# Hybrid gated-convolution and delta-rule layer with post-norm feed-forward block

A Trainium2 kernel in Tile, and a series of changes to it. Each change is traced through the code, then its result is given.

The kernel walks a list of weight blocks: SyncE loads each block into a `raw` tile, ScalarE and VectorE split it into a high and a low float32r part, and TensorE multiplies both parts with split activations into a PSUM accumulator. When a group's last block is done, `matmuls` queues the group's evacuation functions for the following steps with `at`. A generator, `side`, interleaves the delta-rule work of `gdn` for two groups of four heads, and `sample` runs beside it from the list `aux` to update the per-sequence states in `S0`. Early constants and `wbar` live inside `ao0`, the first tile of tag `ao`, so that space passes to later tiles once they have been read. Tile derives the waits from the reads and writes in traced order and passes a slot on only after its old holder's accesses.

## The inputs

The reference program's inputs, by name, type and shape:

~~~text
x_prompt: float32 [1, 256, 2048]
x_sample: float32 [8, 4, 2048]
state_conv_a: float32 [1, 8, 2, 1024]
state_gdn_conv: float32 [1, 8, 3, 3072]
state_gdn: float32 [1, 8, 8, 128, 128]
w_in: float32 [1, 2048, 11280]
conv_a_w: float32 [1, 3, 1024]
gdn_conv_w: float32 [1, 4, 3072]
a_log: float32 [1, 8]
dt_bias: float32 [1, 8]
gdn_norm_w: float32 [1, 128]
w_a_out: float32 [1, 1024, 2048]
w_b_out: float32 [1, 1024, 2048]
w_o: float32 [1, 2048, 2048]
ln1_g: float32 [1, 2048]
ln1_b: float32 [1, 2048]
w_up: float32 [1, 2048, 8192]
w_down: float32 [1, 8192, 2048]
ln2_g: float32 [1, 2048]
ln2_b: float32 [1, 2048]
~~~

## The kernel

This version passes the check below. Parts that the changes do not touch are left out, as marked.

~~~python
from contextlib import ExitStack
import numpy as np
import concourse.bass as bass
import concourse.tile as tile
from concourse import mybir
from concourse._compat import with_exitstack
F32 = mybir.dt.float32
F32R = mybir.dt.float32r
I32 = mybir.dt.int32
AF = mybir.ActivationFunctionType
ALU = mybir.AluOpType
PSUM = bass.MemoryType.PSUM
P = 128
D = 2048
NP_ = 256
NS = 32
NT = NP_ + NS
NX = NT + 2
KT = D // P
H = 8
DFF = 8192
ALPHA = 2.0 ** 0.25
LN_EPS = 1e-5
NORM_EPS = 1e-6
INV_D = 1.0 / D
C_GB, C_GC, C_H, C_Q, C_K, C_V, C_Z, C_BA, C_MA, C_MB = (
    0, 1024, 2048, 3072, 4096, 5120, 6144, 7168, 7184, 9232)
GW = 256
KB = 4
AHEAD = 3
def _constants():
# ... lines 32 to 36 left out
    f["lrem"] = (k > m) & (k // 64 == m // 64)
    f["ones"] = np.ones((P, P))
    f["hm"] = k // 64 == m // 64
    i = np.arange(64)[None, :]
    f["lc"] = (k % 64) <= i
    f["mbias"] = np.where((k % 64) <= i, 0.0, -1e30)
    f["mask8"] = (k % 64) // 8 == i // 8
    f["i8"] = k % 8 == np.arange(8)[None, :]
    f["i8u"] = k % 8 < np.arange(8)[None, :]
    f["bo8"] = k // 8 == m // 8
    ks = k - 96
    mt = m % 32
    inb = (ks >= 0) & (ks // 4 == mt // 4)
    f["lcums"] = inb & (ks <= mt)
    f["lrems"] = inb & (ks > mt)
    f["lsp"] = ks == mt
    same = k // 4 == m // 4
    f["l4"] = same & (k <= m)
    f["mbias4"] = np.where(same & (k <= m), 0.0, -1e30)
    f["mask1s"] = same & (k % 2 == 0) & (m == k + 1)
    f["sel"] = (k // 32) == (np.arange(8)[None, :] % 4)
    f["bm3"] = (ks >= 0) & (ks // 4 == np.arange(8)[None, :])
    f["bmask"] = (k % 32) // 4 == np.arange(8)[None, :]
    f["hmask"] = (k // 64) == np.arange(2)[None, :]
    offs, cols, o = {}, [], 0
    f["quart"] = (k % 32 == m % 32) * 0.25
    f["rowhi"] = np.isin(k, (0, 2, 3)) * 1.0
    f["rowlo"] = np.isin(k, (1, 4)) * 1.0
    early = ("lcum", "lrem", "lcums", "lrems", "lsp", "bm3", "hmask")
    late = ("quart", "rowhi", "rowlo")
    for n, a in [(n, a) for n, a in f.items() if n not in early + late] + [(n, f[n]) for n in early + late]:
        if n in (early[0], late[0]):
            offs["early" if n == early[0] else "late"] = o
        a = np.broadcast_to(np.asarray(a, np.float32), (P, a.shape[1]))
        offs[n] = (o, o + a.shape[1])
        o += a.shape[1]
        cols.append(a)
    fm = np.ascontiguousarray(np.concatenate(cols, 1), dtype=np.float32)
    g = {}
# ... lines 76 to 80 left out
    for n, a in g.items():
        io[n] = (o, o + a.shape[1])
        o += a.shape[1]
        cols.append(np.asarray(a, np.int32))
    im = np.ascontiguousarray(np.concatenate(cols, 1), dtype=np.int32)
    return fm, offs, im, io
CF, CF_AT, CI, CI_AT = _constants()
@with_exitstack
def hybrid_kernel(ctx: ExitStack, tc: tile.TileContext, A):
    nc = tc.nc
    ctx.enter_context(tc.manual_schedule())
    def pool(name, bufs=1, **kw):
        return ctx.enter_context(tc.tile_pool(name=name, bufs=bufs, **kw))
# ... lines 94 to 99 left out
    counter = [0]
    def nm(s):
        counter[0] += 1
        return f"{s}{counter[0]}"
    def gtile():
        n = nm("g")
        return gp.tile([P, 512], F32, tag="g", name=n)
    def bc(ap, n):
        sh = list(ap.shape)
        return ap.unsqueeze(len(sh)).to_broadcast(sh + [n])
    def bmid(ap, n):
        sh = list(ap.shape)
        return ap.unsqueeze(1).to_broadcast([sh[0], n] + sh[1:])
    act, dve, pe, gps, sp = nc.scalar, nc.vector, nc.tensor, nc.gpsimd, nc.sync
    def tt(out, a, b, op):
        dve.tensor_tensor(out=out, in0=a, in1=b, op=op)
    def stt(out, a, s, b, o0, o1):
        dve.scalar_tensor_tensor(out=out, in0=a, scalar=s, in1=b, op0=o0, op1=o1)
    MUL, ADD, SUB, MIN, MAX = ALU.mult, ALU.add, ALU.subtract, ALU.min, ALU.max
    w_in = A["w_in"][0]
    blocks = []
    def add_group(W, col0, row0, nk, acts, evac, width=NT):
        gi = dict(W=W, col0=col0, acts=acts, evac=evac, width=width)
        for j in range(nk // KB):
            blocks.append((gi, row0 + j * KB * P, j * KB, j == 0, j == nk // KB - 1))
# ... lines 125 to 127 left out
    def at(i, f):
        due.setdefault(i, []).append(f)
    def load(i):
        if i >= len(blocks):
            return
        gi, r0, k0, _, _ = blocks[i]
        t = wp.tile([P, KB, GW], F32, tag="raw", name=nm("raw"))
        sp.dma_start(t, gi["W"][r0:r0 + KB * P, gi["col0"]:gi["col0"] + GW]
                     .rearrange("(k p) c -> p k c", p=P))
        raw[i] = t
    def split_hi(i, step=KB):
        if i < len(blocks):
            his[i] = wp.tile([P, KB, GW], F32R, tag="hi", name=nm("hi"))
            for k in range(0, KB, step):
                act.copy(his[i][:, k:k + step], raw[i][:, k:k + step])
    def split_lo(i, step=KB):
        if i < len(blocks):
            los[i] = wp.tile([P, KB, GW], F32R, tag="lo", name=nm("lo"))
            r = raw.pop(i)
            for k in range(0, KB, step):
                tt(los[i][:, k:k + step], r[:, k:k + step], his[i][:, k:k + step], SUB)
    def matmuls(i):
        gi, r0, k0, first, last = blocks[i]
        if first:
            gi["ps"] = acp.tile([P, 2, 512], F32, tag="acc", name=nm("acc"))
# ... lines 153 to 156 left out
        for k in range(KB):
            for t in range(2):
# ... lines 159 to 165 left out
                pe.matmul(o, wh, xl_, start=False, stop=False)
                pe.matmul(o, wl, xh_, start=False, stop=en)
                if fill:
                    fill.pop(0)()
        if last:
            for n, f in enumerate(gi["evac"]):
                at(i + 1 + n, lambda f=f: f(ps))
    NE, NL = CF_AT["early"], CF_AT["late"]
    cf = cp.tile([P, NE], F32, name="cf")
    ci = cp.tile([P, CI.shape[1]], I32, name="ci")
    ao0 = ap_.tile([P, 2, H, NT], F32, tag="ao", name="ao0").rearrange("p a h t -> p (a h t)")
    cfe = ao0[:, 0:NL - NE]
    ph = {}
    def cst(n):
        a, b = CF_AT[n]
        if a >= NL:
            return ph["late"][:, a - NL:b - NL]
        return cf[:, a:b] if a < NE else cfe[:, a - NE:b - NE]
    def msk(n):
        a, b = CI_AT[n]
        return ci[:, a:b]
    ident = cst("ident")
    ones = cst("ones")
    xh = xp.tile([P, KT, NT], F32R, tag="XH", name="xh")
    xl = xp.tile([P, KT, NT], F32R, tag="XL", name="xl")
    hw = cp.tile([P, 24, 28], F32, name="hw")
    hwa = cp.tile([P, 8, 19], F32, name="hwa")
    lnp = cp.tile([P, 33], F32, name="lnp")
    wbar = ao0[:, 1024:1024 + 16 * KT].rearrange("p (k c) -> p k c", c=16)
    arow = cp.tile([P, 2, 8], F32, name="arow")
    epsc = cp.tile([P, 3], F32, name="epsc")
    stB = cp.tile([P, 24, 27], F32, name="stB")
    stA = cp.tile([P, 8, 18], F32, name="stA")
    gd = {}
    acts_x = lambda: (xh, xl)
    hooks = {}
    def conv_evac(sec, G, p):
        def piece(t):
# ... lines 204 to 206 left out
            def f(ps):
                gpool = gd["pool"]
                w1 = gpool.tile([P, 640], F32, tag="w1", name=nm("w1"), bufs=2)
                pad, cv = w1[:, 0:320], w1[:, 320:640]
                tl["cv"] = cv
                sm = pad[:, 259:315].rearrange("p (b s) -> p b s", s=7)
                gps.memset(pad[:, 0:3], 0.0)
                gps.tensor_copy(sm[:, :, 0:3], hw[:, ti, 0:24].rearrange("p (b j) -> p b j", j=3))
                act.copy(pad[:, 3:259], ps[:, t, 0:NP_])
                act.copy(sm[:, :, 3:7], ps[:, t, NP_:NT].rearrange("p (b s) -> p b s", s=4))
                c = cv[:, 0:312]
                dve.tensor_scalar(out=c, in0=pad[:, 0:312], scalar1=hw[:, ti, 24:25], scalar2=None, op0=MUL)
                for j in range(1, 4):
                    stt(c, pad[:, j:j + 312], hw[:, ti, 24 + j:25 + j], c, MUL, ADD)
                gps.tensor_copy(stB[:, ti, :].rearrange("p (g j) -> p g j", j=3),
                                pad[:, 256:319].rearrange("p (g s) -> p g s", s=7)[:, :, 0:3])
            def f2(ps):
                cv = tl["cv"]
                cs = cv[:, 259:315].rearrange("p (b s) -> p b s", s=7)[:, :, 0:4]
                if sec == 2:
                    act.activation(gd["v", G][:, hh // 2, :, hh % 2, :],
                                   cv[:, 0:NP_].rearrange("p (c x) -> p c x", c=4), AF.Silu)
                    act.activation(gd["vs", G][:, hh], cs, AF.Silu)
                else:
                    side_ = hh % 2 if sec == 1 else 1 - hh % 2
                    act.activation(gd["kq", G][:, hh, :, side_, :],
                                   cv[:, 0:NP_].rearrange("p (c x) -> p c x", c=4), AF.Silu)
                    act.activation(gd["kqs", G][:, 1 - sec, hh], cs, AF.Silu)
            return f, f2
        (a0, a1), (b0, b1) = piece(0), piece(1)
        def last(ps):
            a1(ps)
            b1(ps)
# ... lines 240 to 247 left out
    def h_evac(p):
        def f(ps):
            hs = gd["pool"].tile([P, 2, NT], F32, tag="hs", name=nm("hs"))
            act.copy(hs, ps[:, :, 0:NT])
            gd["hs"] = hs
        return [f]
    def gc_evac(p):
        def f(ps):
            pool_ = gd["pool"]
            pc, cc = (pool_.tile([P, 640], F32, tag="w1", name=nm("w1"), bufs=2).rearrange("p (t c) -> p t c", t=2)
# ... lines 258 to 267 left out
        def f2(ps):
            pc, cc = gd["pc"], gd["cc"]
            for t in range(2):
                ti = 2 * p + t
                c = cc[:, t, 0:304]
                dve.tensor_scalar(out=c, in0=pc[:, t, 0:304], scalar1=hwa[:, ti, 16:17], scalar2=None, op0=MUL)
                for j in range(1, 3):
                    stt(c, pc[:, t, j:j + 304], hwa[:, ti, 16 + j:17 + j], c, MUL, ADD)
                gps.tensor_copy(stA[:, ti, :].rearrange("p (g j) -> p g j", j=2),
                                pc[:, t, 256:310].rearrange("p (g s) -> p g s", s=6)[:, :, 0:2])
        return [f, f2]
    def gb_evac(p):
        def f(ps):
            cc = gd["cc"]
            tt(gd["ao"][:, 0, 2 * p:2 * p + 2, 0:NP_], ps[:, :, 0:NP_], cc[:, :, 0:NP_], MUL)
            for t in range(2):
                tt(gd["ao"][:, 0, 2 * p + t, NP_:NT].rearrange("p (b s) -> p b s", s=4),
                   ps[:, t, NP_:NT].rearrange("p (b s) -> p b s", s=4),
                   cc[:, t, 258:306].rearrange("p (b s) -> p b s", s=6)[:, :, 0:4], MUL)
        return [f]
# ... lines 288 to 292 left out
    def z_evac(p):
        def f(ps):
            sz = gd["pool"].tile([P, 2, NT], F32, tag="hs", name=nm("sz"))
            act.activation(sz, ps[:, :, 0:NT], AF.Silu)
            o = gd["ao"][:, 1, 2 * p:2 * p + 2, :]
            stt(o, sz, lnp[:, 32:33], o, MUL, MUL)
        return [f]
# ... lines 300 to 303 left out
    def sig_evac(ps):
        sg = ph["pool"].tile([P, 2, NT], F32, tag="sg", name=nm("sg"), bufs=2)
        act.activation(sg, ps[:, :, 0:NT], AF.Sigmoid)
        ph["sg"] = sg
    def ya_evac(p):
        def f(ps):
            tt(ph["mg"][:, 2 * p:2 * p + 2, :], ps[:, :, 0:NT], ph["sg"], MUL)
        return [f]
    def yb_evac(p):
        def f(ps):
            if p == 0:
                ph["mh"] = ph["pool"].tile([P, KT, NT], F32R, tag="R1", name="mh")
                ph["ml"] = ph["pool"].tile([P, KT, NT], F32R, tag="R2", name="ml")
            s = slice(2 * p, 2 * p + 2)
            t = ph["pool"].tile([P, 2, NT], F32, tag="yt", name=nm("yt"), bufs=2)
            tt(t, ps[:, :, 0:NT], ph["sg"], MUL)
            tt(t, t, ph["mg"][:, s, :], ADD)
            act.copy(ph["mh"][:, s, :], t)
            tt(ph["ml"][:, s, :], t, ph["mh"][:, s, :], SUB)
        return [f]
    for p in range(8):
        add_group(w_in, C_MA + GW * p, 0, KT, acts_x, [sig_evac])
        add_group(A["w_a_out"][0], GW * p, 0, 8, lambda: (ph["ah"], ph["al"]), ya_evac(p))
    for p in range(8):
        add_group(w_in, C_MB + GW * p, 0, KT, acts_x, [sig_evac])
        add_group(A["w_b_out"][0], GW * p, 0, 8, lambda: (ph["oh"], ph["ol"]), yb_evac(p))
    def wo_evac(p):
        q = slice(2 * p, 2 * p + 2)
        def resid(ps):
            pl = ph["pool"]
            if p == 0:
                ph["dl"] = pl.tile([P, KT, NX], F32R, tag="R3", name="dl")
                ph["dh"] = pl.tile([P, KT, NX], F32R, tag="R4", name="dh")
                t = ap_.tile([P, 2, H, NT], F32, tag="ao", name="lns").rearrange("p a h t -> p (a h) t")
                ph["qa"], ph["da"], ph["c"] = t[:, 0:2], t[:, 2:4], t[:, 4]
                ph["ln"] = [t[:, 5 + u] for u in range(4)]
                dh, dl = ph["dh"], ph["dl"]
                gbc = lnp[:, 0:32].rearrange("p (a k) -> p k a", a=2)
                act.copy(dh[:, :, NT:NX], gbc)
                tt(dl[:, :, NT:NX], gbc, dh[:, :, NT:NX], SUB)
            ph["s"] = pl.tile([P, 2, NT], F32, tag="yt", name=nm("s"), bufs=2)
            dd = ph["s"]
            stt(dd, xh[:, q, :], ALPHA, ps[:, :, 0:NT], MUL, ADD)
            stt(dd, xl[:, q, :], ALPHA, dd, MUL, ADD)
            if p:
                tt(dd, dd, bmid(ph["c"], 2), SUB)
        def shift(ps):
            cps = gtile()
            dd = ph["s"]
            pe.matmul(cps[:, 0:NT], ones, dd[:, 0, :], start=True, stop=False)
            pe.matmul(cps[:, 0:NT], ones, dd[:, 1, :], start=False, stop=True)
            act.mul(ph["c"], cps[:, 0:NT], 1.0 / 256)
            tt(dd, dd, bmid(ph["c"], 2), SUB)
        def scaled(ps):
            dd, qa, da = ph["s"], ph["qa"], ph["da"]
            sd = ph["pool"].tile([P, 2, NT], F32, tag="sg", name=nm("sd"), bufs=2)
            for u in range(2):
                k = 2 * p + u
                dve.tensor_scalar(out=sd[:, u, :], in0=dd[:, u, :], scalar1=lnp[:, k:k + 1], scalar2=None, op0=MUL)
            act.copy(ph["dh"][:, q, 0:NT], sd)
            tt(ph["dl"][:, q, 0:NT], sd, ph["dh"][:, q, 0:NT], SUB)
        def sums(ps):
            dd, qa, da = ph["s"], ph["qa"], ph["da"]
            if p == 0:
                act.activation(qa, dd, AF.Square)
                act.copy(da, dd)
            else:
                s2 = ph["pool"].tile([P, 2, NT], F32, tag="sg", name=nm("sq"), bufs=2)
                act.activation(s2, dd, AF.Square)
                tt(da, da, dd, ADD)
                tt(qa, qa, s2, ADD)
        def both(*fs):
            def f(ps):
                for g in fs:
                    g(ps)
            return f
        if p == 0:
            return [resid, lambda ps: None, shift, both(scaled, sums)]
        if p < 7:
            return [resid, both(scaled, sums)]
        return [both(resid, scaled, sums), lambda ps: None, lambda ps: None, norms]
    def norms(ps):
        qa, da = ph["qa"], ph["da"]
        s1, s2 = gtile(), gtile()
        for t, u in ((s1, da), (s2, qa)):
            pe.matmul(t[:, 0:NT], ones, u[:, 0, :], start=True, stop=False)
            pe.matmul(t[:, 0:NT], ones, u[:, 1, :], start=False, stop=True)
        dm, va, av, nb = ph["ln"]
        act.mul(dm, s1[:, 0:NT], INV_D)
        tt(va, dm, dm, MUL)
        stt(va, s2[:, 0:NT], INV_D, va, MUL, SUB)
        act.activation(va, va, AF.Sqrt, bias=epsc[:, 0:1])
        dve.reciprocal(out=av, in_=va)
        stt(nb, dm, -1.0, av, MUL, MUL)
        act.mul(lnp[:, 16:32], lnp[:, 16:32], ALPHA)
        ph["acc"] = ph["pool"].tile([P, KT, NT], F32, tag="R1", name="acc")
    def residual1(p):
        tl = {}
        def f():
            _, _, av, nb = ph["ln"]
            q = slice(2 * p, 2 * p + 2)
            t = ph["pool"].tile([P, 2, NT], F32, tag="yt", name=nm("x1"), bufs=2)
            tt(t, ph["dh"][:, q, 0:NT], ph["dl"][:, q, 0:NT], ADD)
            tt(t, t, bmid(av, 2), MUL)
            for u in range(2):
                k = 2 * p + u
                stt(t[:, u, :], nb, lnp[:, k:k + 1], t[:, u, :], MUL, ADD)
            tl["t"] = t
        def f2():
            for u in range(2):
                k = 2 * p + u
                act.activation(ph["acc"][:, k, :], tl["t"][:, u, :], AF.Identity, bias=lnp[:, 16 + k:17 + k],
                               scale=ALPHA)
# ... lines 417 to 419 left out
    def up_evac(c, p):
        tl = {}
        def f(ps):
            pl = ph["pool"]
            _, _, av, nb = ph["ln"]
            if p == 0:
                ph["hh"] = xp.tile([P, KT, NT], F32R, tag="XH", name=nm("hh"))
                ph["hl"] = xp.tile([P, KT, NT], F32R, tag="XL", name=nm("hl"))
            s = slice(2 * p, 2 * p + 2)
            r = pl.tile([P, 2, NT], F32, tag="sg", name=nm("r"), bufs=2)
            q = pl.tile([P, 2, NT], F32, tag="yt", name=nm("r2"), bufs=2)
            w = pl.tile([P, 2, 2], F32, tag="w2", name=nm("w2"), bufs=2)
# ... lines 432 to 438 left out
        def f2(ps):
            s = slice(2 * p, 2 * p + 2)
            act.copy(ph["hh"][:, s, :], tl["q"])
            tt(ph["hl"][:, s, :], tl["q"], ph["hh"][:, s, :], SUB)
        return [f, f2]
    def down_evac(c, p):
        def f(ps):
            a = ph["acc"][:, 2 * p:2 * p + 2, :]
            tt(a, a, ps[:, :, 0:NT], ADD)
# ... lines 448 to 453 left out
            def rest(ps):
                for _ in hold:
                    for _ in _:
                        pass
                if p < 5:
                    tail_rows(p - 1)
            return [f, lambda ps: hold.extend(filter(None, [out_tiles(p, ps)])), rest]
        return [f]
    def tail_consts():
        g3 = ph["pool"].tile([P, KT, NT], F32, tag="R2", name="g3").rearrange("p k t -> p (k t)")
# ... lines 464 to 474 left out
    def tail_tiles():
        pl = ph["pool"]
        g4 = pl.tile([P, D + 256], F32R, tag="R4", name="g4")
        ph["m5"], ph["st5"] = g4[0:5, 0:D], g4[0:5, D:D + 256]
        r5 = pl.tile([P, KT * NX], F32, tag="R3", name="r5")
        ph["r5"] = r5[:, 0:2 * D].rearrange("p (a c) -> p a c", a=2)
        ph["Ys"], ph["cs"] = ph["r5"][:, 1, 0:512], ph["r5"][:, 1, 512:768]
        ph["bn"] = r5[:, 4096:4288].rearrange("p (b k s) -> p b k s", b=2, k=16)
        ph["bns"] = r5[:, 4288:4312].rearrange("p (k s) -> p k s", k=4)
        ph["sm"] = r5[:, 4320:4352]
        sp.dma_start(r5[0:3, 0:D], A["ln2_g"].to_broadcast([3, D]))
        sp.dma_start(r5[3:5, 0:D], A["ln2_b"].to_broadcast([2, D]))
    def tail_rows(n):
        c = slice(512 * n, 512 * n + 512)
        r5, m5 = ph["r5"], ph["m5"][:, c]
        raw_, lo = r5[0:5, 0, c], r5[0:5, 1, 1536:2048]
        act.copy(m5, raw_)
        tt(lo, raw_, m5, SUB)
        dve.tensor_scalar(out=m5, in0=m5, scalar1=cst("rowhi")[0:5, 0:1], scalar2=None, op0=MUL)
        stt(m5, lo, cst("rowlo")[0:5, 0:1], m5, MUL, ADD)
    def out_tiles(p, ps):
        if p == 0:
            ph["Y"] = ap_.tile([P, 2, D], F32, tag="ao", name="Y")
# ... lines 498 to 506 left out
        for u in range(2):
            for b in range(2):
                dve.bn_stats(out=bn[:, b, 2 * p + u, :], in_=gv[u][:, b, :])
        def scaled():
            for u in range(2):
                c = slice(256 * p + P * u, 256 * p + P * u + P)
                tt(Y[:, :, c], gv[u], bmid(ph["g2"][:, c], 2), MUL)
# ... lines 514 to 517 left out
        def sample():
            g2 = gtile()[:, 0:P]
            pe.transpose(g2, cs, ident)
            yield
            dve.bn_stats(out=ph["bns"][:, w, :], in_=g2)
            tt(Ys[:, w * P:(w + 1) * P], g2, ph["gs"][:, w * P:(w + 1) * P], MUL)
# ... lines 524 to 530 left out
    def final():
# ... lines 532 to 535 left out
        R = ph["pool"].tile([P, 2, 5], F32R, tag="mv", name="R")
# ... lines 537 to 555 left out
        def prepare(i):
            if i < 8:
                b, n = units[i]
                rank1[i] = gtile()
                pe.matmul(rank1[i], ph["st5"][:, b * P:(b + 1) * P], ph["m5"][:, 512 * n:512 * n + 512],
                          start=True, stop=True)
# ... lines 562 to 590 left out
    for c in range(4):
        for p in range(8):
            add_group(A["w_up"][0], 2048 * c + GW * p, 0, KT, lambda: (ph["dh"], ph["dl"]), up_evac(c, p), NX)
        if c == 3:
            mark["down3"] = len(blocks)
        for p in range(8):
            add_group(A["w_down"][0], GW * p, 2048 * c, KT, lambda: (ph["hh"], ph["hl"]), down_evac(c, p))
    tx_cm = tc.tile_pool(name="tx", bufs=1)
    tx = tx_cm.__enter__()
    warm = tx.tile([P, 512], mybir.dt.bfloat16, name="warm")
# ... lines 601 to 604 left out
    xr = [tx.tile([P, 3, 512], F32, name=f"xr{i}") for i in range(4)]
    xpr = A["x_prompt"][0].rearrange("(b p) f -> p b f", p=P)
    xsr = A["x_sample"].rearrange("b t f -> (b t) f")
    sp.dma_start(cf[:, 0:128], A["cf"][:, 0:128])
    for i in range(4):
        c = slice(512 * i, 512 * i + 512)
        sp.dma_start(xr[i][:, 0:2, :], xpr[:, :, c])
        sp.dma_start(xr[i][0:NS, 2, :], xsr[:, c])
        load(i)
    sp.dma_start(cf[:, 128:], A["cf"][:, 128:NE])
    sp.dma_start(cfe, A["cf"][:, NE:NL])
    sp.dma_start(ci, A["ci"])
    hwr = tx.tile([112, 768], F32, name="hwr")
    har = tx.tile([76, 256], F32, name="har")
    for g in range(4):
        c, c2 = slice(768 * g, 768 * g + 768), slice(256 * g, 256 * g + 256)
        gps.dma_start(hwr[28 * g:28 * g + 24, :], A["state_gdn_conv"][0].rearrange("b j c -> (b j) c")[:, c])
        gps.dma_start(hwr[28 * g + 24:28 * g + 28, :], A["gdn_conv_w"][0][:, c])
        gps.dma_start(har[19 * g:19 * g + 16, :], A["state_conv_a"][0].rearrange("b j c -> (b j) c")[:, c2])
        gps.dma_start(har[19 * g + 16:19 * g + 19, :], A["conv_a_w"][0][:, c2])
    lnr = tx.tile([33, P], F32, name="lnr")
    sp.dma_start(lnr[0:16, :], A["ln1_g"].rearrange("o (k p) -> (o k) p", p=P))
    sp.dma_start(lnr[16:32, :], A["ln1_b"].rearrange("o (k p) -> (o k) p", p=P))
    sp.dma_start(lnr[32:33, :], A["gdn_norm_w"])
    sp.dma_start(wbar, w_in[:, C_BA:C_BA + 16].rearrange("(k p) c -> p k c", p=P))
    sp.dma_start(arow[:, 0, :], A["a_log"].to_broadcast([P, 8]))
    sp.dma_start(arow[:, 1, :], A["dt_bias"].to_broadcast([P, 8]))
    gps.memset(epsc[:, 0:1], LN_EPS)
    gps.memset(epsc[:, 1:2], NORM_EPS)
    gps.memset(epsc[:, 2:3], 1.28e-10)
    def x_tile(k):
        i, kk = k // 4, k % 4
        g = gtile()
        for b in range(2):
            pe.transpose(g[:, b * P:(b + 1) * P], xr[i][:, b, kk * P:(kk + 1) * P], ident)
        pe.transpose(g[:, NP_:NT], xr[i][0:NS, 2, kk * P:(kk + 1) * P], ident[0:NS, 0:NS])
        act.copy(xh[:, k, :], g[:, 0:NT])
        tt(xl[:, k, :], g[:, 0:NT], xh[:, k, :], SUB)
    def hist_tiles():
        g = gtile()
# ... lines 645 to 647 left out
        for u in range(2):
            pe.transpose(g2[:, u * 112:u * 112 + 112], hwr[:, (4 + u) * P:(5 + u) * P], ident[0:112, 0:112])
            pe.transpose(g2[:, 224 + u * 76:300 + u * 76], har[:, u * P:(u + 1) * P], ident[0:76, 0:76])
        pe.transpose(g2[:, 376:409], lnr, ident[0:33, 0:33])
        hv = hw.rearrange("p (g u) c -> p u g c", u=6)
        act.copy(hv[:, 0:4], g[:, 0:448].rearrange("p (u g c) -> p u g c", u=4, g=4))
        act.copy(hv[:, 4:6], g2[:, 0:224].rearrange("p (u g c) -> p u g c", u=2, g=4))
        act.copy(hwa.rearrange("p (g u) c -> p u g c", u=2),
                 g2[:, 224:376].rearrange("p (u g c) -> p u g c", u=2, g=4))
        act.copy(lnp, g2[:, 376:409])
    G_ = {}
    def gates():
        wba = gd["pool"].tile([P, KT, 32], F32R, tag="S0", name="wba")
        act.copy(wba[:, :, 0:16], wbar)
        tt(wba[:, :, 16:32], wbar, wba[:, :, 0:16], SUB)
        for _ in range(3):
            yield
        gb = gtile()
        for u, xx in enumerate((xh, xl)):
            for k in range(KT):
                pe.matmul(gb[0:32, 0:NT], wba[:, k, :], xx[:, k, :],
                          start=(k == 0 and u == 0), stop=(k == KT - 1 and u == 1))
            yield
        ba = gd["pool"].tile([P, 2, NT], F32, tag="hs", name="ba")[0:32, 0, :]
        act.copy(ba, gb[0:32, 0:NT])
        yield
        gt = gtile()
        for t, c in enumerate((0, 128, 160)):
            pe.transpose(gt[:, t * 32:t * 32 + 32], ba[:, c:c + P], ident[0:32, 0:32])
        bt = cp.tile([P, 3, 32], F32, name="bt")
        bs = cp.tile([P, 3, 16], F32, name="bs")
# ... lines 679 to 681 left out
        be = cp.tile([P, 3, 2, 8], F32, name="be")
        beta, g = be[:, :, 0, :], be[:, :, 1, :]
        act.activation(beta, bs[:, :, 0:8], AF.Sigmoid)
        u = cp.tile([P, 3, 8], F32, name="gu")
        e = cp.tile([P, 3, 8], F32, name="ge")
        w = cp.tile([P, 3, 8], F32, name="gw")
        ea = cp.tile([P, 8], F32, name="gea")
        tt(u, bs[:, :, 8:16], bmid(arow[:, 1, :], 3), ADD)
        stt(e, u, -1.0, u, MUL, MIN)
        act.activation(e, e, AF.Exp)
        act.activation(ea, arow[:, 0, :], AF.Exp)
        dve.tensor_scalar(out=w, in0=e, scalar1=1.0, scalar2=None, op0=ADD)
        stt(e, w, 1.0, e, SUB, SUB)
        act.activation(w, w, AF.Ln)
        tt(w, w, e, SUB)
        stt(w, u, 0.0, w, MAX, ADD)
        stt(g, w, -1.0, bmid(ea, 3), MUL, MUL)
        g2 = cp.tile([P, 2, 8, 2], F32, name="g2")
        tt(g2, bc(g[:, 0:2, :], 2), cst("hmask").unsqueeze(1).unsqueeze(1).to_broadcast([P, 2, 8, 2]), MUL)
        gm = cp.tile([P, 8, 8], F32, name="gm")
# ... lines 702 to 713 left out
        ge = cp.tile([P, 96], F32, name="gexp")
        qt = cp.tile([P, 6, 2, 8], F32, name="qt")
# ... lines 716 to 720 left out
        gpt = cp.tile([P, 6, 4, 4], F32, name="gpt")
        gsw = cp.tile([P, 4, 4], F32, name="gsw")
# ... lines 723 to 730 left out
        s4 = cp.tile([P, 4, 8], F32, name="s4")
        s1 = cp.tile([P, 4, 2], F32, name="s1")
# ... lines 733 to 735 left out
        sx = cp.tile([P, 4, 2], F32, name="sx")
# ... lines 737 to 745 left out
    def gdn(G):
# ... lines 747 to 750 left out
        S0 = pl.tile([P, 4, 8, P], F32, tag="S0", name=nm("S0"))
        for hh in range(4):
            gps.dma_start(S0[:, hh], A["state_gdn"][0, :, 4 * G + hh].rearrange("b d e -> d b e"))
        def T(shape, tag):
            return pl.tile(shape, F32, tag=tag, name=nm(tag))
        def qc(ap):
            return ap.rearrange("p c r -> p (c r)")
# ... lines 758 to 817 left out
        E = T([P, 4, 2, 64], "E")
# ... lines 819 to 838 left out
        U = T([P, 8, 64], "U")
# ... lines 840 to 860 left out
        def states_of(hh):
            for u in range(2):
                gps.tensor_copy(kqm[:, 32 * u:32 * u + 544].rearrange("p (b x) -> p b x", x=68)[:, :, 0:4],
                                kqs[:, u, hh])
            o = pk[64 * (hh % 2):64 * (hh % 2) + 64, (hh // 2) * P:(hh // 2) * P + P]
            for b in range(8):
                pe.matmul(o, kqm[:, 64 * b:64 * b + 64], S0[:, hh, b, :], start=(b == 0), stop=(b == 7))
            for u in range(2):
                act.copy(kso[32 * hh:32 * hh + 32, u, :], o[32 * u:32 * u + 32, :])
        def pairs(out, a, b):
            for q in range(8):
                for par in range(2):
                    r = rows[par]
                    pe.matmul(out[r, q * 64:q * 64 + 64], a[r, q, :], b[r, q, :], start=True, stop=True)
# ... lines 875 to 877 left out
        n88 = gtile()
        pe.matmul(n88, cst("bo8"), X.rearrange("p q c -> p (q c)"), start=True, stop=True)
        nb = n88.rearrange("p (q k j) -> p q k j", q=8, k=8)
        dve.tensor_copy(u8, bmid(i8, 8))
        for j in range(1, 8):
            tt(t8[:, :, 0:j + 1], u8[:, :, 0:j + 1], nb[:, :, 0:j + 1, j], MUL)
            dve.tensor_reduce(out=u8[:, :, j], in_=t8[:, :, 0:j + 1], axis=mybir.AxisListType.X, op=ADD)
        tt(U.rearrange("p q (b j) -> p q b j", b=8), u8.unsqueeze(2).to_broadcast([P, 8, 8, 8]),
           cst("mask8").rearrange("p (b j) -> p b j", b=8).unsqueeze(1).to_broadcast([P, 8, 8, 8]), MUL)
        dve.transpose(out=Tf, in_=Uf)
        for _ in range(3):
            yield
        for s in (8, 16, 32):
# ... lines 891 to 895 left out
            pairs(pq, X, U)
            dve.copy_predicated(U, bmid(msk(s), 8), pq.rearrange("p (q c) -> p q c", c=64))
            if s < 32:
                dve.transpose(out=Tf, in_=Uf)
            states_of({8: 1, 16: 2, 32: 3}[s])
            yield
        for par in range(2):
            act.copy(U128[rows[par], :, 64 * par:64 * par + 64], U[rows[par]])
        osm = T([P, P], "osm")
        done = []
        def sample():
            sp1 = gtile()
            pe.matmul(sp1[:, 0:128], kst, kst, start=True, stop=True)
            pe.matmul(sp1[:, 128:256], kst, qst, start=True, stop=True)
            pe.matmul(sp1[:, 256:384], G_["s_g"][:, G:G + 1].to_broadcast([P, P]), cst("l4"), start=True, stop=True)
            pe.transpose(sp1[:, 384:512], vfs.rearrange("p h b t -> p (h b t)"), ident)
            nMs = T([P, P], "nMs")
            aTs = T([P, P], "aTs")
            Us = T([P, P], "Us")
            stt(Es, sp1[:, 256:384], G_["s_ngc"][:, G:G + 1], cst("mbias4"), ADD, ADD)
            act.activation(Es, Es, AF.Exp)
            vs = T([P, P], "vs")
            act.mul(vs, sp1[:, 384:512], snk)
            stt(nMs, sp1[:, 0:128], sc[:, 2:3], Es, MUL, MUL)
            stt(aTs, sp1[:, 128:256], srk, Es, MUL, MUL)
            tt(Us, nMs, cst("mask1s"), MUL)
            tt(Us, Us, ident, ADD)
            dve.transpose(out=Ts, in_=Us)
            yield
            yield
            pxs = gtile()
            pe.matmul(pxs[:, 0:P], nMs, Ts, start=True, stop=True)
            act.copy(Xs, pxs[:, 0:P])
            stt(vs, kso[:, 0, :], G_["s_neg"][:, G:G + 1], vs, MUL, ADD)
            act.mul(osm, kso[:, 1, :], G_["s_eg"][:, G:G + 1])
            yield
            pqs = gtile()
            pe.matmul(pqs[:, 0:P], Xs, Us, start=True, stop=True)
            dve.copy_predicated(Us, msk("s"), pqs[:, 0:P])
            yield
            pv_ = gtile()
            pe.matmul(pv_[:, 0:P], Us, vs, start=True, stop=True)
            vns = T([P, P], "vns")
            act.mul(vns, pv_[:, 0:P], sc[:, 1:2])
            yield
            po = gtile()
            pe.matmul(po[:, 0:P], aTs, vns, start=True, stop=True)
            tt(osm, osm, po[:, 0:P], ADD)
            done.append(1)
            kdx = pl.tile([P, 2, P], F32R, tag="kdx", name=nm("kdx"))
            vnx = pl.tile([P, 2, P], F32R, tag="kso", name=nm("vnx"))
            for w, src in ((kdx, kds), (vnx, vns)):
                act.copy(w[:, 0, :], src)
                tt(w[:, 1, :], src, w[:, 0, :], SUB)
            vm = []
            for u, tag in enumerate(("vmh", "vml")):
                vm.append(pl.tile([P, 8, P], F32R, tag=tag, name=nm(tag)))
                yield
                gps.tensor_tensor(out=vm[u], in0=bmid(vnx[:, u, :], 8), in1=bc(cst("bmask"), P), op=MUL)
            yield
            for hh in range(4):
                for j in range(2):
                    pn = gtile()
                    r = slice(32 * hh, 32 * hh + 32)
                    w = slice(4 * j, 4 * j + 4)
                    pe.matmul(pn, kdx[r, 0, :], vm[0][r, w, :], start=True, stop=False)
                    pe.matmul(pn, kdx[r, 0, :], vm[1][r, w, :], start=False, stop=False)
                    pe.matmul(pn, kdx[r, 1, :], vm[0][r, w, :], start=False, stop=True)
                    for b in range(4):
                        bb = 4 * j + b
                        stt(S0[:, hh, bb, :], S0[:, hh, bb, :], G_["egls"][:, bb, 4 * G + hh:4 * G + hh + 1],
                            pn[:, b * P:(b + 1) * P], MUL, ADD)
                    yield
                gps.dma_start(A["new_gdn_sample"][0, :, 4 * G + hh].rearrange("b d e -> d b e"), S0[:, hh])
        while cur[0] < mark["kqv_end", G] + 3:
            yield
        aux.append(sample())
        v = T([P, 4, 2, P], "v")
        for u in range(2):
            vt = gtile()
            for w in range(4):
                pe.transpose(vt[:, w * P:(w + 1) * P], vf[:, w % 2, 2 * u + w // 2].rearrange("p a x -> p (a x)"), ident)
            tt(v[:, 2 * u:2 * u + 2].rearrange("p c r x -> p (c r) x"), vt.rearrange("p (q x) -> p q x", q=4),
               bc(nr[:, 4 * u:4 * u + 4], P), MUL)
        yield
        S = T([P, 4, P], "E")
        o = T([P, 4, 2, P], "xt")
        for c in range(4):
            blk, half = c // 2, c % 2
            if c:
# ... lines 986 to 989 left out
                for hh in range(4):
                    r = rows[hh % 2]
                    stt(v[r, c, hh // 2, :], p1[r, hh, :], G_["neg"][r, c, 2 * G + hh // 2:2 * G + hh // 2 + 1],
                        v[r, c, hh // 2, :], MUL, ADD)
                for par in range(2):
                    r = rows[1 - par]
                    tt(o[r, c], p1[r, par::2, :], bc(G_["egs"][r, c, pr], P), MUL)
                yield
            p2 = gtile()
# ... lines 999 to 1019 left out
            yield
        gps.dma_start(A["new_gdn_prompt"][0, 0, hs].rearrange("h d e -> d h e"), S)
        while not done:
            yield
# ... lines 1024 to 1034 left out
        dve.reciprocal(out=so, in_=so)
        tt(of, of, bc(so[:, 0:8], P), MUL)
        act.mul(osm, osm, so[:, 8:9])
        yield
# ... lines 1039 to 1041 left out
            for w in range(4):
                pe.transpose(pt[:, w * P:(w + 1) * P], of[:, 4 * u + w, :], ident)
            pv = pt.rearrange("p (c r s x) -> p s c r x", c=2, r=2, s=2)
            for par in range(2):
                act.copy(gd["ao"][:, 1, 4 * G + par:4 * G + 4:2, P * u:P * u + P].rearrange("p r (c x) -> p c r x", c=2),
                         pv[:, 1 - par])
        pt = gtile()
        pe.transpose(pt[:, 0:P], osm, ident)
        act.copy(gd["ao"][:, 1, hs, NP_:NT], pt[:, 0:P].rearrange("p (h t) -> p h t", h=4))
        yield
    def states():
        while cur[0] < mark["z"]:
            yield
        tags = ["gl", "vmh", "vml"]
        for src, n, npr, ntl, prompt, sample in (
                (stB, 27, 3, 24, A["new_gdn_conv_prompt"][0, 0], A["new_gdn_conv_sample"][0]),
                (stA, 18, 2, 8, A["new_conv_a_prompt"][0, 0], A["new_conv_a_sample"][0])):
            for q0 in range(0, ntl // 4, 4):
                nq = min(4, ntl // 4 - q0)
                pt = gtile()
                st = gd["pool"].tile([P, 512], F32, tag=tags.pop(), name=nm("st"))
                for q in range(nq):
                    t = 4 * (q0 + q)
                    pe.transpose(pt[0:4 * n, q * P:(q + 1) * P], src[:, t:t + 4, :].rearrange("p t r -> p (t r)"),
                                 ident)
                act.copy(st[0:4 * n, 0:nq * P], pt[0:4 * n, 0:nq * P])
                for u in range(4):
                    so = st[n * u:n * u + n, 0:nq * P].rearrange("r (q c) -> r q c", c=P)
                    for dst, r in ((prompt, slice(0, npr)), (sample.rearrange("b j c -> (b j) c"), slice(npr, n))):
                        d = dst.rearrange("r (q u c) -> r q u c", u=4, c=P)
                        gps.dma_start(d[:, q0:q0 + nq, u, :], so[r])
                yield
    def side():
        yield from gates()
        for G in range(2):
            while cur[0] < mark["kqv", G] + 20 or aux:
                yield
            yield from gdn(G)
        aux.append(states())
    cur = [0]
    aux = []
    his[0] = wp.tile([P, KB, GW], F32R, tag="hi", name=nm("hi"))
    los[0] = wp.tile([P, KB, GW], F32R, tag="lo", name=nm("lo"))
    t = raw.pop(0)
    for k in range(KB + 2):
        if k < KB:
            x_tile(k)
        if k > 1:
            act.copy(his[0][:, k - 2], t[:, k - 2])
            tt(los[0][:, k - 2], t[:, k - 2], his[0][:, k - 2], SUB)
    load(4)
    for i in range(3):
        split_hi(i + 1, 2)
        split_lo(i + 1, 2)
        load(i + 5)
        fill.extend(lambda k=k: x_tile(k) for k in range(4 * i + 4, 4 * i + 8))
        matmuls(i)
    for i in range(4, AHEAD + 3):
# ... lines 1100 to 1102 left out
    sgen = side()
    gcm = None
    for p in range(8):
        for n, f in enumerate(residual1(p)):
            at(mark["up"] + 6 + 4 * p + n, f)
    for i in range(3, len(blocks)):
        cur[0] = i
        split_hi(i + AHEAD)
        if i == 4:
            hist_tiles()
            tx_cm.__exit__(None, None, None)
            gcm = tc.tile_pool(name="gdn", bufs=1)
            gpool = gcm.__enter__()
            gd["pool"] = gpool
            for G in range(2):
                gd["kq", G] = gpool.tile([P, 4, 4, 2, 64], F32, tag="kq", name=f"kq{G}", bufs=2)
                gd["kqs", G] = gpool.tile([P, 2, 4, 8, 4], F32, tag="kqs", name=f"kqs{G}", bufs=2)
                gd["v", G] = gpool.tile([P, 2, 4, 2, 64], F32, tag="vf", name=f"vf{G}")
                gd["vs", G] = gpool.tile([P, 4, 8, 4], F32, tag="vfs", name=f"vfs{G}")
        if i > 3 and sgen:
# ... lines 1123 to 1130 left out
            if i == mark["conv"] + 1:
                gd["ao"] = ap_.tile([P, 2, H, NT], F32, tag="ao", name="ao")
# ... lines 1133 to 1135 left out
        if i == mark["merge"]:
# ... lines 1137 to 1139 left out
            r1 = p3.tile([P, KT, NT], F32R, tag="R1", name="ahl")
            r4 = p3.tile([P, KT, NX], F32R, tag="R4", name="ohl")
            ph["mg"] = p3.tile([P, KT, NX], F32, tag="R3", name="mg")[:, :, 0:NT]
            def halves(key, r, src):
                for q in range(2):
                    s = slice(4 * q, 4 * q + 4)
                    s8 = slice(8 + 4 * q, 12 + 4 * q)
                    act.copy(r[:, s, 0:NT], src[:, s, :])
                    tt(r[:, s8, 0:NT], src[:, s, :], r[:, s, 0:NT], SUB)
                ph[key + "h"], ph[key + "l"] = r[:, 0:8, :], r[:, 8:16, :]
# ... lines 1150 to 1161 left out
_INS = ['x_prompt', 'x_sample', 'state_conv_a', 'state_gdn_conv', 'state_gdn', 'w_in', 'conv_a_w', 'gdn_conv_w',
        'a_log', 'dt_bias', 'gdn_norm_w', 'w_a_out', 'w_b_out', 'w_o', 'ln1_g', 'ln1_b', 'w_up', 'w_down',
        'ln2_g', 'ln2_b']
_OUTS = [('y_prompt', (1, 256, 2048)), ('y_sample', (8, 4, 2048)), ('new_conv_a_prompt', (1, 1, 2, 1024)),
# ... lines 1166 to 1168 left out
def kernel(**inputs):
# ... lines 1170 to 1175 left out
    for name, a in given.items():
        arrays[f"in_{name}_dram"] = a
        aps[name] = nc.dram_tensor(f"in_{name}_dram", a.shape, mybir.dt.from_np(a.dtype), kind="ExternalInput").ap()
    for i, (name, shape) in enumerate(_OUTS):
        aps[name] = nc.dram_tensor(f"out_{i}_dram", shape, F32, kind="ExternalOutput").ap()
# ... lines 1181 to 1185 left out
~~~

## The check

Each version is built for the chip and then run in the instruction-level simulator with its race detector on. The run must end, and the outputs must be finite and agree with the reference within bounds. A version can fail by a data race (a PSUM bank conflict among them), a semaphore race, a deadlock, NaN or inf, wrong values, a read of memory that it has not written, or a refusal by the build. The simulator fills memory that was never written with NaN and refuses most reads of bytes that still belong to an earlier tile. Tile gives a tile its slot at its first write; tiles of one tag take their slots in the order in which the code first writes them, while other ready work may be reordered; a deadlock over slots is found when the kernel is built.

## Change 1, to the kernel above

~~~diff
--- before.py
+++ after.py
@@ -62,7 +62,8 @@
     f["quart"] = (k % 32 == m % 32) * 0.25
     f["rowhi"] = np.isin(k, (0, 2, 3)) * 1.0
     f["rowlo"] = np.isin(k, (1, 4)) * 1.0
-    early = ("lcum", "lrem", "lcums", "lrems", "lsp", "bm3", "hmask")
+    f["same32"] = k % 32 == m % 32
+    early = ("same32", "lcum", "lrem", "lcums", "lrems", "lsp", "bm3", "hmask")
     late = ("quart", "rowhi", "rowlo")
     for n, a in [(n, a) for n, a in f.items() if n not in early + late] + [(n, f[n]) for n in early + late]:
         if n in (early[0], late[0]):
~~~

The change adds a 128-column constant `same32` to the packed table and places it first in the `early` group, so that group starts with it. Two things are to be checked: whether the enlarged `cfe` slice of `ao0` ends at or before column 1024, where `wbar` begins, and whether `offs["early"]` is recorded at the column where `same32` starts, so that `cst` finds every constant.

`cfe = ao0[:, 0:NL - NE]` holds the early group, and `wbar` begins at column 1024 of the same tile. Matrices built from `k` and `m` are 128 columns wide: `cst("l4")`, one of them, fills `sp1[:, 256:384]`. `same32`, `lrem`, `lcums`, `lrems` and `lsp` make 640 columns, `bm3` adds 8 and `hmask` 2, so 650. That leaves 374 columns for `lcum`; at the 128 of its partner `lrem` the group is 778 wide, and the load of `A["cf"][:, NE:NL]` stops 246 columns short of `wbar`.

`same32` enters `f` before the packing list is built, is filtered from the list's first part, and heads the second, which follows the order of `early`. At that entry `n in (early[0], late[0])` is true, and `offs["early"]` takes `o` before `o += a.shape[1]`. `NE` is thus the start of `same32`, the width of `cf` is unchanged, and `lcum` onwards moves by 128 both in the table and in `a - NE`. Late entries and `NL` move together, so `cst` returns the same values as before.

Verdict: it passes the check.

Result: the version passed the check.

## Change 2, on top of change 1

~~~diff
--- before.py
+++ after.py
@@ -195,6 +195,7 @@
     wbar = ao0[:, 1024:1024 + 16 * KT].rearrange("p (k c) -> p k c", c=16)
     arow = cp.tile([P, 2, 8], F32, name="arow")
     epsc = cp.tile([P, 3], F32, name="epsc")
+    same32 = cp.tile([P, P], F32R, name="same32")
     stB = cp.tile([P, 24, 27], F32, name="stB")
     stA = cp.tile([P, 8, 18], F32, name="stA")
     gd = {}
@@ -659,6 +660,7 @@
     G_ = {}
     def gates():
         wba = gd["pool"].tile([P, KT, 32], F32R, tag="S0", name="wba")
+        act.copy(same32, cst("same32"))
         act.copy(wba[:, :, 0:16], wbar)
         tt(wba[:, :, 16:32], wbar, wba[:, :, 0:16], SUB)
         for _ in range(3):
@@ -904,6 +906,8 @@
             act.copy(U128[rows[par], :, 64 * par:64 * par + 64], U[rows[par]])
         osm = T([P, P], "osm")
         done = []
+        def decay(hh):
+            gps.tensor_tensor(out=S0[:, hh], in0=S0[:, hh], in1=bc(G_["egls"][:, :, 4 * G + hh], P), op=MUL)
         def sample():
             sp1 = gtile()
             pe.matmul(sp1[:, 0:128], kst, kst, start=True, stop=True)
@@ -924,12 +928,16 @@
             dve.transpose(out=Ts, in_=Us)
             yield
             yield
+            for hh in range(2):
+                decay(hh)
             pxs = gtile()
             pe.matmul(pxs[:, 0:P], nMs, Ts, start=True, stop=True)
             act.copy(Xs, pxs[:, 0:P])
             stt(vs, kso[:, 0, :], G_["s_neg"][:, G:G + 1], vs, MUL, ADD)
             act.mul(osm, kso[:, 1, :], G_["s_eg"][:, G:G + 1])
             yield
+            for hh in range(2, 4):
+                decay(hh)
             pqs = gtile()
             pe.matmul(pqs[:, 0:P], Xs, Us, start=True, stop=True)
             dve.copy_predicated(Us, msk("s"), pqs[:, 0:P])
~~~

The change copies `same32` into a tile of its own in `gates` and calls a new `decay(hh)` on all four heads of `S0` within `sample`. Two things are to be checked: whether each head of `S0` is multiplied by `G_["egls"]` exactly once before it is stored, and whether every read of `S0` in `states_of` comes before `decay` overwrites it.

`sample` calls `decay` for `hh` in `range(2)` and again in `range(2, 4)`, so each of the four heads of `S0` is multiplied once there; sequence `bb` gets the factor `G_["egls"][:, bb, 4 * G + hh]`. Further down, the update `stt(S0[:, hh, bb, :], S0[:, hh, bb, :], G_["egls"][:, bb, 4 * G + hh:4 * G + hh + 1],` is untouched and multiplies by that same element before it adds `pn`. Each head is therefore scaled twice: the stored state is `egls` squared times `S0`, plus `pn`, where one factor belongs.

The printed `states_of` calls, for heads 1, 2 and 3, stand in the `for s in (8, 16, 32)` loop, ahead of `aux.append(sample())`. Their matmuls read `S0` before `decay` is traced, and Tile makes the overwrite wait for those reads, so their rows of `kso` are computed from the undecayed state.

The copy into `same32` has no reader. The damage stays in `S0`, which the DMA at the end of each head writes to `new_gdn_sample` with the old state decayed too far.

Verdict: it gives wrong values.

Result: the version gave wrong values.

~~~text
output 0 (1, 256, 2048): relative error 3.953e-06 (under 2e-2 is asked for); farthest at (0, 1, 1243): -18.34131622314453 for -18.341581344604492
output 1 (8, 4, 2048): relative error 3.136e-06 (under 2e-2 is asked for); farthest at (2, 1, 1778): -25.85727882385254 for -25.85748863220215
output 2 (1, 1, 2, 1024): relative error 1.192e-06 (under 2e-2 is asked for); farthest at (0, 0, 1, 860): 3.366774082183838 for 3.366786241531372
output 3 (1, 1, 3, 3072): relative error 8.357e-07 (under 2e-2 is asked for); farthest at (0, 0, 0, 1152): 2.7768547534942627 for 2.7768478393554688
output 4 (1, 1, 8, 128, 128): relative error 2.746e-06 (under 2e-2 is asked for); farthest at (0, 0, 7, 108, 115): 0.3057974874973297 for 0.3057954013347626
[cut]
~~~

## Change 3, to the kernel above

~~~diff
--- before.py
+++ after.py
@@ -350,8 +350,7 @@
         def shift(ps):
             cps = gtile()
             dd = ph["s"]
-            pe.matmul(cps[:, 0:NT], ones, dd[:, 0, :], start=True, stop=False)
-            pe.matmul(cps[:, 0:NT], ones, dd[:, 1, :], start=False, stop=True)
+            pe.matmul(cps[:, 0:NT], ones, ph["c"], start=True, stop=True)
             act.mul(ph["c"], cps[:, 0:NT], 1.0 / 256)
             tt(dd, dd, bmid(ph["c"], 2), SUB)
         def scaled(ps):
@@ -378,10 +377,13 @@
                     g(ps)
             return f
         if p == 0:
-            return [resid, lambda ps: None, shift, both(scaled, sums)]
+            return [resid, lambda ps: tt(ph["c"], ph["s"][:, 0, :], ph["s"][:, 1, :], ADD), shift, both(scaled, sums)]
         if p < 7:
             return [resid, both(scaled, sums)]
-        return [both(resid, scaled, sums), lambda ps: None, lambda ps: None, norms]
+        return [both(resid, scaled, sums), halve, lambda ps: None, lambda ps: None, norms]
+    def halve(ps):
+        for u in (ph["qa"], ph["da"]):
+            tt(u[:, 0, :], u[:, 0, :], u[:, 1, :], ADD)
     def norms(ps):
         qa, da = ph["qa"], ph["da"]
         s1, s2 = gtile(), gtile()
~~~

The change adds the two halves on the vector engine, into `ph["c"]` before `shift` and into `qa` and `da` in a new step `halve`, and moves `norms` one step later. Two things are to be checked: whether the matmuls in `norms` count each half of `qa` and `da` exactly once, and whether `norms` still fills `ph["ln"]` before `up_evac` reads it.

`sums` accumulates feature tile `2 * p` in index 0 of `qa` and `da` and tile `2 * p + 1` in index 1. `halve` then runs `tt(u[:, 0, :], u[:, 0, :], u[:, 1, :], ADD)` on both, so index 0 holds the sum of the halves while index 1 keeps its own half. `norms` still multiplies `ones` with `u[:, 0, :]` and then accumulates `u[:, 1, :]`. Each odd feature tile is counted twice: 8 × (128 + 256) = 3072 terms are summed, yet the result is scaled by `INV_D`, one part in 2048.

`at(i + 1 + n` puts `halve` at step i + 2 and `norms` at i + 5. The `w_up` groups take `ph["dh"]`, which this stage writes, and hold `KT // KB` = 4 blocks, so the first `up_evac` is queued from block i + 4 or later, for step i + 5 or later, behind `norms` in the `due` list. That order holds.

The wrong mean and variance go into `av` and `nb`. `up_evac` and `residual1` take both from `ph["ln"]`, so `y_prompt` and `y_sample` come out wrong.

Verdict: it gives wrong values.

Result: the version gave wrong values.

~~~text
output 0 (1, 256, 2048): relative error 9.881e-02 (under 2e-2 is asked for); farthest at (0, 106, 544): 2.0438413619995117 for -1.8486416339874268
output 1 (8, 4, 2048): relative error 9.833e-02 (under 2e-2 is asked for); farthest at (2, 0, 411): 4.593319892883301 for 0.8943575620651245
output 2 (1, 1, 2, 1024): relative error 1.192e-06 (under 2e-2 is asked for); farthest at (0, 0, 1, 860): 3.366774082183838 for 3.366786241531372
output 3 (1, 1, 3, 3072): relative error 8.357e-07 (under 2e-2 is asked for); farthest at (0, 0, 0, 1152): 2.7768547534942627 for 2.7768478393554688
output 4 (1, 1, 8, 128, 128): relative error 2.746e-06 (under 2e-2 is asked for); farthest at (0, 0, 7, 108, 115): 0.3057974874973297 for 0.3057954013347626
[cut]
~~~

## Change 4, on top of change 1

~~~diff
--- before.py
+++ after.py
@@ -195,6 +195,7 @@
     wbar = ao0[:, 1024:1024 + 16 * KT].rearrange("p (k c) -> p k c", c=16)
     arow = cp.tile([P, 2, 8], F32, name="arow")
     epsc = cp.tile([P, 3], F32, name="epsc")
+    same32 = cp.tile([P, P], F32R, name="same32")
     stB = cp.tile([P, 24, 27], F32, name="stB")
     stA = cp.tile([P, 8, 18], F32, name="stA")
     gd = {}
@@ -659,6 +660,7 @@
     G_ = {}
     def gates():
         wba = gd["pool"].tile([P, KT, 32], F32R, tag="S0", name="wba")
+        act.copy(same32, cst("same32"))
         act.copy(wba[:, :, 0:16], wbar)
         tt(wba[:, :, 16:32], wbar, wba[:, :, 0:16], SUB)
         for _ in range(3):
@@ -943,25 +945,42 @@
             pe.matmul(po[:, 0:P], aTs, vns, start=True, stop=True)
             tt(osm, osm, po[:, 0:P], ADD)
             done.append(1)
-            kdx = pl.tile([P, 2, P], F32R, tag="kdx", name=nm("kdx"))
-            vnx = pl.tile([P, 2, P], F32R, tag="kso", name=nm("vnx"))
-            for w, src in ((kdx, kds), (vnx, vns)):
-                act.copy(w[:, 0, :], src)
-                tt(w[:, 1, :], src, w[:, 0, :], SUB)
-            vm = []
-            for u, tag in enumerate(("vmh", "vml")):
-                vm.append(pl.tile([P, 8, P], F32R, tag=tag, name=nm(tag)))
+            xs = pl.tile([P, 2, 2, P], F32R, tag="gl", name=nm("xs"))
+            for w, src in enumerate((kds, vns)):
+                act.copy(xs[:, 0, w, :], src)
+                tt(xs[:, 1, w, :], src, xs[:, 0, w, :], SUB)
+            yield
+            yield
+            banks = []
+            for pair in range(2):
+                pb = gtile()
+                for u in range(2):
+                    r = slice(32 * (2 * pair + u), 32 * (2 * pair + u) + 32)
+                    for part in range(2):
+                        pe.matmul(pb[:, 256 * u:256 * u + 256], same32[r, :],
+                                  xs[r, part].rearrange("p w d -> p (w d)"), start=(part == 0), stop=(part == 1))
+                banks.append(pb.rearrange("p (u w d) -> p u w d", u=2, w=2))
+            kv3 = []
+            for pair in range(2):
+                kv = pl.tile([P, 2, 2, P], F32R, tag=("U", "gl")[pair], name=nm("kv3"))
+                kv3.append(kv)
+                act.copy(kv, banks[pair])
+                for w, a_, b_ in ((0, 64, 128), (1, 32, 64), (1, 96, 128)):
+                    tt(kv[a_:b_, :, w, :], banks[pair][a_:b_, :, w, :], kv[a_:b_, :, w, :], SUB)
                 yield
-                gps.tensor_tensor(out=vm[u], in0=bmid(vnx[:, u, :], 8), in1=bc(cst("bmask"), P), op=MUL)
+            vm = {}
+            def spread(hh):
+                if hh < 4:
+                    vm[hh] = pl.tile([P, 8, P], F32R, tag=("vmh", "vml")[hh % 2], name=nm("vm"))
+                    gps.tensor_tensor(out=vm[hh], in0=bmid(kv3[hh // 2][:, hh % 2, 1, :], 8), in1=bc(cst("bmask"), P),
+                                      op=MUL)
+            spread(0)
             yield
             for hh in range(4):
+                spread(hh + 1)
                 for j in range(2):
                     pn = gtile()
-                    r = slice(32 * hh, 32 * hh + 32)
-                    w = slice(4 * j, 4 * j + 4)
-                    pe.matmul(pn, kdx[r, 0, :], vm[0][r, w, :], start=True, stop=False)
-                    pe.matmul(pn, kdx[r, 0, :], vm[1][r, w, :], start=False, stop=False)
-                    pe.matmul(pn, kdx[r, 1, :], vm[0][r, w, :], start=False, stop=True)
+                    pe.matmul(pn, kv3[hh // 2][:, hh % 2, 0, :], vm[hh][:, 4 * j:4 * j + 4, :], start=True, stop=True)
                     for b in range(4):
                         bb = 4 * j + b
                         stt(S0[:, hh, bb, :], S0[:, hh, bb, :], G_["egls"][:, bb, 4 * G + hh:4 * G + hh + 1],
~~~

The change rebuilds the sample-state update: matmuls with `same32` repeat each head's rows into `kv3`, and one matmul per bank replaces three. Two things are to be checked: whether the tiles newly placed under tags `gl` and `U` are first written only after the previous holders' last reads, and whether the four row blocks of `kv3` hold parts whose products sum to the full product.

The printed holder of tag `U` is last read by the copies into `U128`, before `aux.append(sample())`. `xs`, under `gl`, is last read by the eight `same32` matmuls, before the second `kv` is written. Tile holds each first write for the old holder, so both are ordered. Rows 0, 32, 64 and 96 of `kv3` start blocks of high-high, high-low, low-high and low-low parts, whose products sum to the full product.

The remaining place is `pb = gtile()`, 512 fp32 columns, one 2 KiB bank. In `pair` 0, `u` 0 uses `same32[r, :]` at partitions 0 to 31 and `u` 1 at 32 to 63: two row tiles. Both write all 128 partitions of `pb`, in columns 0 to 255 and 256 to 511. The second matmul of `u` 0 and the first of `u` 1 are issued back to back with no wait.

The Trainium skill's page "TensorE: Matmul & The Clock Gate" has such row tiles run concurrently, and "PSUM — Partial Sum Buffer" has their writes to one bank and quadrant collide. Disjoint columns do not separate them, so this is a race, on a chip as well.

Verdict: it fails with a data race.

Result: the version failed with a data race.

~~~text
PsumBankConflict: PSUM bank conflict (core 0): PE WRITE(g274_2488) and the earlier PE WRITE(g274_2488) both use PSUM bank 6, partitions 0-31, and nothing orders them: the earlier instruction is PE instruction #1443 and engine PE is only synchronized with PE instructions through #1415. PSUM collision: two Tensor Engine matmuls from different row tiles (stationary operands at SBUF partitions 0 and 32, tiling mode 32x128) write the same PSUM bank quadrant (partitions 0-127 and 0-127) without ordering. The PE array runs different row tiles of one tiling mode concurrently; on trn2 this is NRT error 1004 (PSUM_COLLISION) at 4 or more fp32 columns per matmul and silently wrong sums at 1-2 columns. Order the two with a semaphore wait, or put them on different banks. (neuron-cc's scheduler fences such pairs, in a pass concourse does not run; Tile serializes the accesses to each PSUM bank.)
[cut]
~~~

## Change 5, on top of change 1

~~~diff
--- before.py
+++ after.py
@@ -195,6 +195,7 @@
     wbar = ao0[:, 1024:1024 + 16 * KT].rearrange("p (k c) -> p k c", c=16)
     arow = cp.tile([P, 2, 8], F32, name="arow")
     epsc = cp.tile([P, 3], F32, name="epsc")
+    same32 = cp.tile([P, P], F32R, name="same32")
     stB = cp.tile([P, 24, 27], F32, name="stB")
     stA = cp.tile([P, 8, 18], F32, name="stA")
     gd = {}
@@ -659,6 +660,7 @@
     G_ = {}
     def gates():
         wba = gd["pool"].tile([P, KT, 32], F32R, tag="S0", name="wba")
+        act.copy(same32, cst("same32"))
         act.copy(wba[:, :, 0:16], wbar)
         tt(wba[:, :, 16:32], wbar, wba[:, :, 0:16], SUB)
         for _ in range(3):
@@ -904,6 +906,8 @@
             act.copy(U128[rows[par], :, 64 * par:64 * par + 64], U[rows[par]])
         osm = T([P, P], "osm")
         done = []
+        def decay(hh):
+            gps.tensor_tensor(out=S0[:, hh], in0=S0[:, hh], in1=bc(G_["egls"][:, :, 4 * G + hh], P), op=MUL)
         def sample():
             sp1 = gtile()
             pe.matmul(sp1[:, 0:128], kst, kst, start=True, stop=True)
@@ -924,12 +928,16 @@
             dve.transpose(out=Ts, in_=Us)
             yield
             yield
+            for hh in range(2):
+                decay(hh)
             pxs = gtile()
             pe.matmul(pxs[:, 0:P], nMs, Ts, start=True, stop=True)
             act.copy(Xs, pxs[:, 0:P])
             stt(vs, kso[:, 0, :], G_["s_neg"][:, G:G + 1], vs, MUL, ADD)
             act.mul(osm, kso[:, 1, :], G_["s_eg"][:, G:G + 1])
             yield
+            for hh in range(2, 4):
+                decay(hh)
             pqs = gtile()
             pe.matmul(pqs[:, 0:P], Xs, Us, start=True, stop=True)
             dve.copy_predicated(Us, msk("s"), pqs[:, 0:P])
@@ -943,31 +951,49 @@
             pe.matmul(po[:, 0:P], aTs, vns, start=True, stop=True)
             tt(osm, osm, po[:, 0:P], ADD)
             done.append(1)
-            kdx = pl.tile([P, 2, P], F32R, tag="kdx", name=nm("kdx"))
-            vnx = pl.tile([P, 2, P], F32R, tag="kso", name=nm("vnx"))
-            for w, src in ((kdx, kds), (vnx, vns)):
-                act.copy(w[:, 0, :], src)
-                tt(w[:, 1, :], src, w[:, 0, :], SUB)
-            vm = []
-            for u, tag in enumerate(("vmh", "vml")):
-                vm.append(pl.tile([P, 8, P], F32R, tag=tag, name=nm(tag)))
-                yield
-                gps.tensor_tensor(out=vm[u], in0=bmid(vnx[:, u, :], 8), in1=bc(cst("bmask"), P), op=MUL)
-            yield
+            xs = pl.tile([P, 2, 2, P], F32R, tag="gl", name=nm("xs"))
+            for w, src in enumerate((kds, vns)):
+                act.copy(xs[:, 0, w, :], src)
+                tt(xs[:, 1, w, :], src, xs[:, 0, w, :], SUB)
+            yield
+            yield
+            kv3 = pl.tile([P, 2, 2, P], F32R, tag="U", name=nm("kv3"))
+            def repeat(hh):
+                if hh < 4:
+                    r = slice(32 * hh, 32 * hh + 32)
+                    pb = gtile()[:, 0:256].rearrange("p (w d) -> p w d", w=2)
+                    for part in range(2):
+                        pe.matmul(pb, same32[r, :], xs[r, part], start=(part == 0), stop=(part == 1))
+                    kv = kv3[:, hh % 2]
+                    act.copy(kv, pb)
+                    for w, a_, b_ in ((0, 64, 128), (1, 32, 64), (1, 96, 128)):
+                        tt(kv[a_:b_, w, :], pb[a_:b_, w, :], kv[a_:b_, w, :], SUB)
+            vm = {}
+            def spread(hh):
+                if hh < 4:
+                    vm[hh] = pl.tile([P, 8, P], F32R, tag=("vmh", "vml")[hh % 2], name=nm("vm"))
+                    gps.tensor_tensor(out=vm[hh], in0=bmid(kv3[:, hh % 2, 1, :], 8), in1=bc(cst("bmask"), P),
+                                      op=MUL)
+            repeat(0)
+            yield
+            repeat(1)
+            spread(0)
+            yield
+            def store(hh):
+                gps.dma_start(A["new_gdn_sample"][0, :, 4 * G + hh].rearrange("b d e -> d b e"), S0[:, hh])
             for hh in range(4):
+                spread(hh + 1)
+                if hh:
+                    store(hh - 1)
                 for j in range(2):
                     pn = gtile()
-                    r = slice(32 * hh, 32 * hh + 32)
-                    w = slice(4 * j, 4 * j + 4)
-                    pe.matmul(pn, kdx[r, 0, :], vm[0][r, w, :], start=True, stop=False)
-                    pe.matmul(pn, kdx[r, 0, :], vm[1][r, w, :], start=False, stop=False)
-                    pe.matmul(pn, kdx[r, 1, :], vm[0][r, w, :], start=False, stop=True)
-                    for b in range(4):
-                        bb = 4 * j + b
-                        stt(S0[:, hh, bb, :], S0[:, hh, bb, :], G_["egls"][:, bb, 4 * G + hh:4 * G + hh + 1],
-                            pn[:, b * P:(b + 1) * P], MUL, ADD)
+                    pe.matmul(pn, kv3[:, hh % 2, 0, :], vm[hh][:, 4 * j:4 * j + 4, :], start=True, stop=True)
+                    sv = S0[:, hh, 4 * j:4 * j + 4, :]
+                    tt(sv, sv, pn.rearrange("p (b e) -> p b e", b=4), ADD)
+                    if j:
+                        repeat(hh + 2)
                     yield
-                gps.dma_start(A["new_gdn_sample"][0, :, 4 * G + hh].rearrange("b d e -> d b e"), S0[:, hh])
+            store(3)
         while cur[0] < mark["kqv_end", G] + 3:
             yield
         aux.append(sample())
@@ -1046,6 +1072,7 @@
             for par in range(2):
                 act.copy(gd["ao"][:, 1, 4 * G + par:4 * G + 4:2, P * u:P * u + P].rearrange("p r (c x) -> p c r x", c=2),
                          pv[:, 1 - par])
+        yield
         pt = gtile()
         pe.transpose(pt[:, 0:P], osm, ident)
         act.copy(gd["ao"][:, 1, hs, NP_:NT], pt[:, 0:P].rearrange("p (h t) -> p h t", h=4))
~~~

The change decays `S0` early with `decay`, updates it by plain addition, builds `kv3` per head with `repeat`, puts `store(hh - 1)` behind `spread(hh + 1)`, and adds a `yield` near the end of `gdn`. Two things are to be checked: whether `repeat(hh + 2)` overwrites its half of `kv3` only after head `hh` has been read, and whether each head of `S0` is decayed exactly once, after `states_of` reads it.

Once `repeat(hh)` has filled it, half `hh % 2` of `kv3` has three readers for head `hh`: `spread(hh)`, traced before the loop or in iteration `hh - 1`, and the two `pn` matmuls of iteration `hh`. `repeat(hh + 2)` stands under `if j:`, after the matmul with `j` 1, so its `act.copy(kv, pb)` follows all three in the trace and Tile makes it wait for GPSIMD and TensorE. `spread(hh + 2)` comes at the top of the next iteration, after the refill. Each `repeat` also takes its own `gtile()` and one 32-row slice `r`, so a bank receives a single row tile.

`decay` is called for `hh` in `range(2)` and then `range(2, 4)`, four heads once each, in a generator appended after the printed `states_of` calls for heads 1, 2 and 3; the overwrite waits for their reads. The update is now `tt(sv, sv, pn.rearrange("p (b e) -> p b e", b=4), ADD)`, with no factor, so `egls` enters once. The slices for `j` 0 and 1 cover the 8 sequences. `store(hh - 1)` follows both additions of that head, and `store(3)` the last.

Verdict: it passes the check.

Result: the version passed the check.

## Change 6, on top of change 5

~~~diff
--- before.py
+++ after.py
@@ -993,7 +993,7 @@
                     if j:
                         repeat(hh + 2)
                     yield
-            store(3)
+                gps.dma_start(A["new_gdn_sample"][0, :, 4 * G + hh].rearrange("b d e -> d b e"), S0[:, hh])
         while cur[0] < mark["kqv_end", G] + 3:
             yield
         aux.append(sample())
@@ -1072,7 +1072,6 @@
             for par in range(2):
                 act.copy(gd["ao"][:, 1, 4 * G + par:4 * G + 4:2, P * u:P * u + P].rearrange("p r (c x) -> p c r x", c=2),
                          pv[:, 1 - par])
-        yield
         pt = gtile()
         pe.transpose(pt[:, 0:P], osm, ident)
         act.copy(gd["ao"][:, 1, hs, NP_:NT], pt[:, 0:P].rearrange("p (h t) -> p h t", h=4))
~~~

The change replaces the final `store(3)` with a DMA of `S0[:, hh]` at the end of each head's iteration, keeps `store(hh - 1)`, and removes a `yield` in `gdn`. Two things are to be checked: whether DMAs that write the same part of `new_gdn_sample` carry the same finished data without a race, and whether every head is stored after both its additions.

Iteration `hh` still runs `store(hh - 1)` when `hh` is not 0, and now also ends with a DMA of `S0[:, hh]`. Heads 0, 1 and 2 go out twice and head 3 once, seven DMAs per group. Between the two copies of one head only `spread(hh + 2)` is traced in this loop, and it writes `vm`; later iterations write other heads of `S0`. Both copies therefore carry the same bytes to the same rows. The Trainium skill's page "DMA: Bandwidth & Descriptors" gives no completion order from a shared queue, but Tile tracks write after write and places the wait.

`tt(sv, sv, pn.rearrange("p (b e) -> p b e", b=4), ADD)` runs for `j` 0 on sequences 0 to 3 and for `j` 1 on 4 to 7. The new DMA stands after that inner loop, and it reads `S0[:, hh]`, so it waits for both VectorE writes. `store(hh - 1)` reaches head 2 at most; head 3 is written by the new line in the last iteration. All four heads leave complete.

Verdict: it passes the check.

Result: the version passed the check.
